# A change to a kernel

A Trainium2 kernel in Tile. Each change is traced through the code before it is run; then its result is given, and at the end why.

## The inputs

From the reference program:

~~~python
D_MODEL = 1024
BATCH = 1
SEQ = 512
DEPTH = 2
HEAD_DIM = 64
N_MEM_HEADS = 4
MEM_WIDTH = N_MEM_HEADS * HEAD_DIM
SEQ_WIDTH = D_MODEL - MEM_WIDTH
N_MEM = 256
ROPE_THETA = 10000.0
DSA_HEADS = SEQ_WIDTH // HEAD_DIM
IDX_HEADS = 8
IDX_DIM = 64
DSA_MAX_TOPK = 256
SPARSE_Q_BLOCK = 32
GLA_HEADS = 4
GLA_DV = SEQ_WIDTH // GLA_HEADS
GLA_DK = GLA_DV // 2
GLA_GATE_RANK = 16
GLA_TAU = 16.0
GLA_CHUNK = 64
N_GROUPS = 4
EXPERTS_PER_GROUP = 8
EXPERT_TOPK = 2
EXPERT_FF = 256
ALPHA = (2 * DEPTH) ** 0.25
BETA = (8 * DEPTH) ** -0.25
LN_EPS = 1e-5
RMS_EPS = 1e-6
N_DSA_LAYERS = (DEPTH + 1) // 2
N_GLA_LAYERS = DEPTH // 2
DSA_SPLITS = [SEQ_WIDTH, SEQ_WIDTH, SEQ_WIDTH, IDX_HEADS * IDX_DIM, IDX_DIM, IDX_HEADS, MEM_WIDTH]
GLA_SPLITS = [GLA_HEADS * GLA_DK, GLA_HEADS * GLA_DK, SEQ_WIDTH, SEQ_WIDTH, GLA_GATE_RANK, MEM_WIDTH]
DSA_IN_WIDTH = sum(DSA_SPLITS)
GLA_IN_WIDTH = sum(GLA_SPLITS)
kernel_name = "hybrid_dsa_gla_memory_hmoe_deepnorm"
~~~

The reference program's inputs, by name, type and shape:

~~~text
x: float32 [1, 512, 1024]
mem: float32 [1, 256, 1024]
positions: int32 [1, 512]
dsa_w_in: float32 [1, 1024, 3144]
dsa_idx_k_g: float32 [1, 64]
dsa_idx_k_b: float32 [1, 64]
gla_w_in: float32 [1, 1024, 2576]
gla_w_gate: float32 [1, 16, 384]
gla_b_gate: float32 [1, 384]
gla_norm_g: float32 [1, 192]
w_mem_kv: float32 [2, 1024, 512]
w_out: float32 [2, 1024, 1024]
ln1_g: float32 [2, 1024]
ln1_b: float32 [2, 1024]
ln2_g: float32 [2, 1024]
ln2_b: float32 [2, 1024]
moe_w_group: float32 [2, 1024, 4]
moe_b_group: float32 [2, 4]
moe_w_router: float32 [2, 4, 1024, 8]
moe_b_router: float32 [2, 4, 8]
moe_w13: float32 [2, 4, 8, 1024, 512]
moe_w2: float32 [2, 4, 8, 256, 1024]
~~~

## The kernel

This version passes the check below. Parts that the changes do not touch are left out, as marked.

~~~python
import itertools
import math
from contextlib import ExitStack, contextmanager, nullcontext
import numpy as np
import concourse.bass as bass
import concourse.tile as tile
from concourse import mybir
from concourse._compat import with_exitstack
F32 = mybir.dt.float32
F32R = mybir.dt.float32r
BF16 = mybir.dt.bfloat16
I32 = mybir.dt.int32
# ... lines 13 to 16 left out
S = 512
NT = S // P
D = 1024
KD = D // P
# ... lines 21 to 28 left out
NE = 32
FF = 256
CAP = 64
QE = 4
# ... lines 33 to 105 left out
class Block:
# ... lines 107 to 118 left out
    def free(self):
        self.arena.put(self)
class Arena:
# ... lines 122 to 131 left out
    def get(self, n, low=False):
# ... lines 133 to 135 left out
        for lo, hi in zip(edge[::2], edge[1::2]):
            for i in sorted({*range(lo, hi - u + 1, u), *range(hi - u, lo - 1, -u)}):
# ... lines 138 to 140 left out
        if best is None:
            raise MemoryError(f"{n} of {self.room()} free")
# ... lines 143 to 162 left out
class Ring:
    def __init__(self, arena, n, count):
        self.blocks = arena.many(count, n)
    def next(self):
        self.blocks.append(self.blocks.pop(0))
        return self.blocks[-1]
    def free(self, n=None):
        for _ in range(n or len(self.blocks)):
            self.blocks.pop(0).free()
# ... lines 172 to 196 left out
class Trunk:
# ... lines 198 to 207 left out
        self.ar = Arena(self.nc, ARENA)
# ... lines 209 to 242 left out
    def split(self, raw, hi, lo, eng=None):
        self.nc.scalar.activation(hi, raw, AF.Copy)
        (eng or self.nc.vector).tensor_sub(lo, raw, hi.bitcast(F32))
    def split_piece(self, view, n, q, kp=2, to=None):
        if not to and self.place in INPL:
# ... lines 248 to 250 left out
        hi, lo = to or (self.ar.get(kp * n), self.ar.get(kp * n))
        self.split(raw.v(kp * n), hi.v(kp * n, dt=F32R), lo.v(kp * n, dt=F32R))
        raw.free()
        return hi, lo, n, kp
    def split_later(self, view, n, q, kp):
        raw = self.ar.get(kp * n)
        self.nc.sync.dma_start(raw.v(kp, n), view[:, kp * q:kp * (q + 1), :])
        def rest():
            hi = self.ar.get(kp * n)
            self.split(raw.v(kp * n), hi.v(kp * n, dt=F32R), raw.v(kp * n, dt=F32R))
            return hi, raw, n, kp
# ... lines 262 to 264 left out
    def piece(self, pieces, k, c0=0, c1=None):
        hi, lo, n, kp = pieces[k // pieces[0][3]]
        at = (k % kp) * n + c0
        w = (n if c1 is None else c1) - c0
        return hi.v(w, dt=F32R, at=at), lo.v(w, dt=F32R, at=at)
    def free_pieces(self, pieces):
        for hi, lo, _, _ in pieces:
            hi.free()
            lo.free()
# ... lines 274 to 288 left out
        nc.vector.tensor_copy(self.before_b, self.c("before"))
# ... lines 290 to 299 left out
    def load_norms(self, layer):
        self.rows = self.ar.get(D, low=True)
        for j, n in enumerate(self.NORMS):
            self.nc.sync.dma_start(self.rows.v(D)[32 * j:32 * j + 1], self.ins[n][layer][None, :])
# ... lines 304 to 306 left out
    def rope_tables(self):
# ... lines 308 to 344 left out
        tmp.free()
# ... lines 346 to 415 left out
    def attend_start(self):
        self.pr, self.pt = Ring(self.ar, 512, 3), Ring(self.ar, 512, 4)
    def attend_end(self):
        self.pr.free()
        self.pt.free()
# ... lines 421 to 511 left out
    def clear(self, Y, quarter):
# ... lines 513 to 516 left out
        zb.free()
    def dsa_layer(self, Y):
        nc, tc, ar = self.nc, self.tc, self.ar
# ... lines 520 to 544 left out
        qms, kds = Ring(ar, 256, 4), Ring(ar, P, 4)
# ... lines 546 to 574 left out
        for b in (kgb, qms, kds):
            b.free()
# ... lines 577 to 600 left out
        memory = self.mem_attention(qmT, kmT, vm, mix)
# ... lines 602 to 610 left out
        for half in range(2):
# ... lines 612 to 614 left out
            if half:
                run(choice)
                run(memory)
                for b in (self.rope_b, qiT_b, kiT_b, acc_b, qmT_b, kv_b):
                    b.free()
# ... lines 620 to 637 left out
        for b in (qT_b, kT_b, v_b, bias_b):
            b.free()
# ... lines 640 to 655 left out
    def post_mixer(self, layer, mix, xsrc, mixer):
        nc, ar, wk = self.nc, self.ar, self.wk
# ... lines 658 to 660 left out
        xb = ar.many(NT, D)
        for i in range(NT):
            nc.sync.dma_start(xb[i].v(D), xsrc[:, i, :])
        N = 256
        st = wk.tile([P, NT, D // N, 6], F32, name="lst", bufs=1)
        def project(c, i, w):
# ... lines 667 to 669 left out
            xa = xb[i].v(N, at=c * N)
            nc.vector.scalar_tensor_tensor(xa, xa, ALPHA, ps[:, :N], op0=OP.mult, op1=OP.add)
            nc.vector.bn_stats(st[:, i, c, :], xa)
        def norm(i):
            x = xb[i].v(D)
# ... lines 675 to 681 left out
        def turn(i):
            x = xb[i].v(D)
# ... lines 684 to 690 left out
        def logits(i):
            x, xT = xb[i].v(D), xTs[i]
# ... lines 693 to 696 left out
            self.copy_act(hi[i], x)
            nc.gpsimd.tensor_sub(lo[i], x, hi[i].bitcast(F32))
# ... lines 699 to 727 left out
        for c in range(done, NC):
# ... lines 729 to 739 left out
            hb, hi, lo = [], [], [b.v(D, dt=F32R) for b in xb]
            self.prefetch(layer)
            with self.in_order():
                for i in range(NT + 3):
                    if i < NT:
                        project(c, i, w)
                        norm(i)
                        for b in mix.tiles[i]:
                            b.free()
                        hb.append(ar.get(D))
                        hi.append(hb[i].v(D, dt=F32R))
# ... lines 751 to 759 left out
        for h, l in mix.cols.values():
            h.free()
            l.free()
        return xb, hb, hi, lo
# ... lines 764 to 915 left out
    def expert_hidden(self, xe, e4, w13):
        nc, wk = self.nc, self.wk
        h = self.mm([P, 512])
        for k in range(KD):
            w = w13(k)
            for c in range(2):
                nc.tensor.matmul(h[c * CAP:(c + 1) * CAP, 0:256], xe[k][:, e4 * CAP:(e4 + 1) * CAP],
                                 w[:, c * 256:(c + 1) * 256], start=(k == 0), stop=(k == KD - 1))
        sa = wk.tile([P, P], F32, name="sa")
        nc.scalar.activation(sa, h[:, 0:P], AF.Silu)
        nc.vector.tensor_mul(sa, sa, h[:, P:2 * P])
        t = self.transposes([sa])
        aT = wk.tile([P, P], F32, name="aT", bufs=3)
        nc.vector.tensor_copy(aT, t[:, 0, :])
        return aT
    def gather(self, q, hi, lo, meanwhile=()):
        nc, wk = self.nc, self.wk
        W = QE * CAP
        oh = wk.tile([P, NT, W], F32R, name="oh", bufs=1)
        for i, n in ((0, 2), (2, 1), (3, 1)) if not q else ((0, 2), (2, 2)):
            ins = nc.vector.tensor_tensor(oh[:, i:i + n].rearrange("p i (e c) -> p i e c", e=QE),
                                          self.c("iota")[:, None, None, 0:CAP].to_broadcast([P, n, QE, CAP]),
                                          self.slm[:, i:i + n, q * QE:(q + 1) * QE, None].to_broadcast([P, n, QE, CAP]),
                                          OP.is_equal)
        if meanwhile:
            with self.tc.issue_after(ins.ins):
                for f in meanwhile:
                    f()
        xe = [v[:, k] for v in (self.xe.next().v(KD // 2, W) for _ in range(2)) for k in range(KD // 2)]
        def products(k, tiles=range(NT)):
            for i in tiles:
                for part in (hi, lo):
                    nc.tensor.matmul(pss[k // 2][:, k % 2, :], part[i][:, k * P:(k + 1) * P], oh[:, i, :],
                                     start=(i == 0 and part is hi), stop=(i == NT - 1 and part is lo))
        pss = {}
        for k2 in range(KD // 2):
            if k2 not in pss:
                pss[k2] = self.mm([P, 2, W])
            ps = pss[k2]
            if q or k2 > 1:
                products(2 * k2)
                products(2 * k2 + 1)
            elif k2 == 0:
                pss[1] = self.mm([P, 2, W])
                for tiles in (range(NT - 1), (NT - 1,)):
                    products(0, tiles)
                    products(2, tiles)
                products(1)
                products(3)
            for kk in range(2):
                k = 2 * k2 + kk
                g, b = self.gT[:, 0, k:k + 1], self.gT[:, 1, k:k + 1]
                if kk:
                    nc.scalar.activation(xe[k], ps[:, kk, :], AF.Identity, bias=b, scale=g)
                else:
                    nc.vector.tensor_scalar(xe[k], ps[:, kk, :], g, b, op0=OP.mult, op1=OP.add)
        pi = self.pv([P, QE // 2, 2, 3])
        for j in range(QE // 2):
            e = q * QE + 2 * j
            for i in range(NT):
                nc.tensor.matmul(pi[:, j], oh[:, i, 2 * j * CAP:2 * (j + 1) * CAP], self.V[:, i, e:e + 2, :],
                                 start=(i == 0), stop=(i == NT - 1))
        val = self.sm.tile([P, QE // 2, 3], F32, name="val")
        for s in range(2):
            nc.vector.tensor_copy(val[s * CAP:(s + 1) * CAP], pi[s * CAP:(s + 1) * CAP, :, s, :])
        wt = self.sm.tile([P, QE // 2], F32, name="wts")
        nc.vector.tensor_add(wt, val[:, :, 1], val[:, :, 2])
        tmp = self.sm.tile([P, QE // 2], F32, name="slt")
        if q < NE // QE - UNG:
            nc.vector.tensor_scalar(tmp, val[:, :, 0], 0.5, 8192.0, op0=OP.is_lt, op1=OP.mult)
            idx = self.sm.tile([P, QE // 2], I32, name="idx")
            nc.vector.scalar_tensor_tensor(idx, val[:, :, 0], -1.0, tmp, op0=OP.add, op1=OP.add)
            return xe, wt, idx
        nc.vector.tensor_scalar(tmp, val[:, :, 0], S + 0.5, -float(S), op0=OP.is_gt, op1=OP.mult)
        nc.vector.tensor_add(tmp, tmp, val[:, :, 0])
        return xe, wt, tmp
    def moe(self, layer, hi, lo, hb, xb, Y, done):
        nc, wk, ar = self.nc, self.wk, self.ar
        NQ = NE // QE
        scat = []
        got, spread = self.gather(0, hi, lo, (self.routing_rows,)), []
        for q in range(NQ):
# ... lines 998 to 1015 stand in the diff
                    for s in range(2):
                        e4 = 2 * j + s
                        w = self.loaded.pop((layer, q * QE + e4))
                        aTs.append(self.expert_hidden(xe, e4, w[1].__getitem__))
                        ws.append(w)
                        for blk in w[0][0]:
                            blk.free()
                        if last and FILL == 0:
                            fill(2 * s)
                            fill(2 * s + 1)
# ... lines 1026 to 1031 stand in the diff
                if local:
                    yb = (ar.get(D), ar.get(D))
                    yh, yl = (b.v(D, dt=F32R) for b in yb)
                else:
                    ys = wk.tile([P, D], F32, name="ys", tag="ys")
                for c in range(2):
                    y = self.pv([P, 512])
                    for f in range(2):
                        for s in range(2):
                            nc.tensor.matmul(y[s * CAP:(s + 1) * CAP, :], aTs[s][:, f * CAP:(f + 1) * CAP],
                                             ws[s][2][2 * f + c], start=(f == 0), stop=(f == 1))
                    cs = slice(c * 512, (c + 1) * 512)
                    if local:
                        nc.scalar.activation(yh[:, cs], y, AF.Copy, scale=wt[:, j:j + 1])
                        nc.vector.scalar_tensor_tensor(yl[:, cs], y, wt[:, j:j + 1], yh[:, cs].bitcast(F32),
                                                       op0=OP.mult, op1=OP.subtract)
                    else:
                        nc.scalar.activation(ys[:, cs], y, AF.Copy, scale=wt[:, j:j + 1])
                for w in ws:
                    for blk in w[0][1]:
                        blk.free()
                if local:
                    ohb = ar.get(S)
                    oh = ohb.v(S, dt=F32R)
                    nc.vector.tensor_scalar(oh, self.c("iota"), idx[:, j:j + 1], None, op0=OP.is_equal)
                    spread.append((oh, yh, yl, (ohb, *yb)))
                    if q == NQ - 2 and j == 0:
                        continue
                    self.combine(layer, hb, spread, done if last else None)
                    for _, _, _, bs in spread:
                        for b in bs:
                            b.free()
                    spread = []
                    continue
                if (q, j) == OVF_AT:
                    self.overflow(layer, hi, lo, Y)
                st = nc.gpsimd.indirect_dma_start(
                    out=Y, out_offset=bass.IndirectOffsetOnAxis(ap=idx[:, j:j + 1], axis=0),
                    in_=ys, in_offset=None, bounds_check=2 * S - 1, oob_is_err=False)
                for s in scat:
                    self.tc.declare_no_dep(st.ins, s.ins, reason="rows of other slots")
                scat.append(st)
    def overflow(self, layer, hi, lo, Y):
        nc, tc, wk = self.nc, self.tc, self.wk
        bs = self.ar.many(2, 512)
        ob = self.ar.get(2048)
        count = nc.values_load(self.novf[0:1, 0:1], min_val=0, max_val=MAXBLK - 1)
        with tc.For_i(0, count, 1) as n:
            e = nc.values_load(self.ovf_e[0:1, bass.ds(n, 1)], engines=[mybir.EngineType.SP], min_val=0, max_val=NE - 1)
            pm = wk.tile([P, 3, NT], F32, name="opm", bufs=1)
            off = wk.tile([P, 1], F32, name="oof", bufs=1)
            nc.sync.dma_start(pm.rearrange("p a i -> p (a i)"), self.ovf_pm[bass.ds(e, 1)].rearrange("o p i -> p (o i)"))
            nc.sync.dma_start(off, self.ovf_off[0:1, bass.ds(n, 1)].to_broadcast([P, 1]))
            w13, w2 = (lambda k, src=src: self.load_rows(src, k, bs[k % 2])[0] for src in self.expert_rows(layer, e))
            nc.vector.tensor_scalar(pm[:, 0, :], pm[:, 0, :], off, None, op0=OP.subtract)
            oh = ob.v(NT, CAP)
            for i in range(NT):
                nc.vector.tensor_scalar(oh[:, i, :], self.c("iota")[:, 0:CAP], pm[:, 0, i:i + 1], None, op0=OP.is_equal)
            xe = [ob.v(CAP, at=256 + k * CAP) for k in range(KD)]
            ps = self.mm([P, KD, CAP])
            for k in range(KD):
                for i in range(NT):
                    for part in (hi, lo):
                        nc.tensor.matmul(ps[:, k, :], part[i].bitcast(F32)[:, k * P:(k + 1) * P], oh[:, i, :],
                                         start=(i == 0 and part is hi), stop=(i == NT - 1 and part is lo))
            for k in range(KD):
                nc.vector.tensor_scalar(xe[k], ps[:, k, :], self.gT[:, 0, k:k + 1], self.gT[:, 1, k:k + 1],
                                        op0=OP.mult, op1=OP.add)
            pi = self.pv([P, 512])
            for i in range(NT):
                nc.tensor.matmul(pi[:CAP, 0:2], oh[:, i, :], pm[:, 1:3, i], start=(i == 0), stop=(i == NT - 1))
            val = wk.tile([CAP, 2], F32, name="oval", bufs=1)
            nc.vector.tensor_copy(val, pi[:CAP, 0:2])
            big = wk.tile([CAP, 1], F32, name="obig", bufs=1)
            nc.vector.tensor_scalar(big, val[:, 0:1], 0.5, 8192.0, op0=OP.is_lt, op1=OP.mult)
            idx = wk.tile([CAP, 1], I32, name="oidx", bufs=1)
            nc.vector.scalar_tensor_tensor(idx, val[:, 0:1], -1.0, big, op0=OP.add, op1=OP.add)
            ys = wk.tile([P, D], F32, name="ys", tag="ys")
            aT = self.expert_hidden(xe, 0, w13)
            for c in range(2):
# ... lines 1112 to 1119 left out
        for blk in (*bs, ob):
            blk.free()
    def residual(self, layer, hb, xb):
        nc, ar = self.nc, self.ar
        gb = ar.get(D), ar.get(D)
        g, b = gb[0].v(D), gb[1].v(D)
        self.spread_norm("ln1_g", g)
        self.spread_norm("ln1_b", b)
        nc.gpsimd.tensor_scalar(b, b, ALPHA, None, op0=OP.mult)
        for i in range(NT):
            x = hb[i].v(D)
            nc.vector.tensor_add(x, hb[i].v(D, dt=F32R).bitcast(F32), xb[i].v(D, dt=F32R).bitcast(F32))
            nc.vector.scalar_tensor_tensor(x, x, ALPHA, g, op0=OP.mult, op1=OP.mult)
            nc.gpsimd.tensor_add(x, x, b)
        for blk in (*gb, *xb):
            blk.free()
    def read_back(self, Y, hb):
        nc, ar = self.nc, self.ar
# ... lines 1138 to 1141 left out
        def add(i):
            x, y = hb[i].v(D), yb[i].v(2, D)
# ... lines 1144 to 1151 left out
            if not YPE[i]:
                yb[i].free()
        self.yb = yb
        return add
    def combine(self, layer, hb, spread, done):
        nc, ar, sm = self.nc, self.ar, self.sm
        if done:
# ... lines 1159 to 1162 left out
            self.rows.free()
            sqb = ar.get(D)
        st = {}
        def add(i):
            x = hb[i].v(D)
# ... lines 1168 to 1179 left out
            if pe:
                self.yb[i].free()
# ... lines 1182 to 1243 left out
        for blk in (*hb, gb, sqb):
            blk.free()
    def gla_x(self):
        nc = self.nc
        xT = [(self.ar.get(4 * S), self.ar.get(4 * S), S, 4) for _ in range(2)]
        def fill(i, x2):
            for h in range(2):
                t = self.transposes([x2[:, (4 * h + j) * P:(4 * h + j + 1) * P] for j in range(4)])
                hi, lo = (b.v(4, S, dt=F32R)[:, :, i * P:(i + 1) * P] for b in xT[h][:2])
                self.copy_act(hi, t)
                nc.vector.tensor_sub(lo, t, hi.bitcast(F32))
        return xT, fill
    def gla_layer(self, x, kv, Y):
        nc, ar, wk = self.nc, self.ar, self.wk
# ... lines 1258 to 1294 left out
        az_b.free()
        a1T_b.free()
# ... lines 1297 to 1309 left out
        memory = self.mem_attention(qmT, kmT, vm, mix)
# ... lines 1311 to 1314 left out
        qmT_b.free()
        kv_b.free()
# ... lines 1317 to 1321 left out
        gt_b.free()
# ... lines 1323 to 1359 left out
        for b in (kT_b, qT_b, bT_b):
            b.free()
# ... lines 1362 to 1384 left out
        kl_b.free()
# ... lines 1386 to 1390 left out
    def gla_out(self, mix, atT, v, qb, st, sr, blocks):
# ... lines 1392 to 1430 left out
        for b in blocks:
            b.free()
    def gla_intra(self, kT, qT, bT, atT):
        nc, ar = self.nc, self.ar
        nc.gpsimd.memset(atT, 0.0)
        ad_b = ar.get(GH * NT * 32)
        ad = ad_b.v(GH * NT, 32)
        nc.gpsimd.memset(ad, 0.0)
        sizes = (64, 32, 16, 8, 4, 2, 1, 0)
        room = [ar.get(GH * S) for _ in range(IBUF)]
        def factors(li, B):
            f_b = room[li % IBUF]
            f = f_b.v(GH, S, parts=GDK)
            halves = lambda t: t.rearrange("p h (n u b) -> p (h n) u b", u=2, b=B)
            bv, fv, kv, qv = (halves(t) for t in (bT, f, kT, qT))
            n = GH * S // (2 * B)
            ref = bv[:, :, 0, B - 1:B].to_broadcast([GDK, n, B])
            nc.vector.tensor_sub(fv[:, :, 0, :], ref, bv[:, :, 0, :])
            nc.vector.tensor_sub(fv[:, :, 1, :], bv[:, :, 1, :], ref)
            nc.scalar.activation(f, f, AF.Exp)
            nc.gpsimd.tensor_mul(fv[:, :, 0, :], fv[:, :, 0, :], kv[:, :, 0, :])
            nc.vector.tensor_mul(fv[:, :, 1, :], fv[:, :, 1, :], qv[:, :, 1, :])
            return f
        def products(li, B, kk, qq):
            if B == 64:
                pps = [self.sc([64, 2, NT, 64]) for _ in range(2)]
                for h in range(GH):
                    for i in range(NT):
                        nc.tensor.matmul(pps[h // 2][:, h % 2, i, :], kk[:, h, i * P:i * P + 64],
                                         qq[:, h, i * P + 64:(i + 1) * P], start=True, stop=True)
                for a, pp in enumerate(pps):
                    nc.vector.tensor_copy(atT[0:64, 2 * a:2 * a + 2, :, 64:128], pp)
            elif B == 32:
                ps = self.sc([P, GH, NT, 32])
                for h in range(GH):
                    for i in range(NT):
                        for c in (0, 2):
                            o = i * P + c * 32
                            nc.tensor.matmul(ps[c * 32:(c + 1) * 32, h, i, :], kk[:, h, o:o + 32],
                                             qq[:, h, o + 32:o + 64], start=True, stop=True)
                for c in (0, 2):
                    nc.vector.tensor_copy(atT[c * 32:(c + 1) * 32, :, :, (c + 1) * 32:(c + 2) * 32],
                                          ps[c * 32:(c + 1) * 32])
            else:
                ps = self.sc([P, GH, NT, 32])
                for h in range(GH):
                    for i in range(NT):
                        for c in range(4):
                            o = i * P + c * 32
                            nc.tensor.matmul(ps[c * 32:(c + 1) * 32, h, i, :], kk[:, h, o:o + 32],
                                             qq[:, h, o:o + 32], start=True, stop=True)
                nc.vector.copy_predicated(ad, self.masks[:, li - 2, None, :].to_broadcast([P, GH * NT, 32]),
                                          ps.rearrange("p h i b -> p (h i) b"))
        waiting = []
        for li, B in enumerate(sizes):
            f = factors(li, B) if B else None
            waiting.append((li, B, kT if f is None else f, qT if f is None else f))
            if len(waiting) == IBUF:
                products(*waiting.pop(0))
            yield
        for w in waiting:
            products(*w)
            yield
        for b in room:
            b.free()
        for c in range(4):
            self.copy_act(atT[c * 32:(c + 1) * 32, :, :, c * 32:(c + 1) * 32].rearrange("p h i b -> p (h i) b"),
                          ad[c * 32:(c + 1) * 32])
        ad_b.free()
        self.dump("atT", atT)
    def run(self):
        nc = self.nc
        self.pools()
        self.nload, self.loaded = [0, 0], {}
        self.later, self.part = [], None
        xsrc = self.ins["x"].rearrange("(i p) d -> p i d", p=P)
        x2d = self.dram.tile([S, D], F32, name="x2d")
        Y = [self.dram.tile([2 * S, D], F32, name="Y", tag=f"Y{layer}") for layer in range(2)]
        self.place = 0
        with self.phase("dsa"):
            mix, mixer = self.dsa_layer(Y[0])
# ... lines 1512 to 1519 stand in the diff
            with self.phase(f"moe{layer}"):
                if layer:
                    def done(i, x):
                        nc.scalar.dma_start(self.out[i * P:(i + 1) * P, :], x)
                else:
                    def done(i, x):
                        if not i:
                            self.next = self.gla_x()
                        self.next[1](i, x)
                        nc.scalar.dma_start(x2d[i * P:(i + 1) * P, :], x)
                self.moe(layer, hi, lo, hb, xb, Y[layer], done)
            if self.stop == f"x2_{layer}":
                return
            if layer == 0:
                self.place = 1
                with self.phase("gla"):
                    mix, mixer = self.gla_layer(self.next[0], self.kv, Y[1])
                xsrc = x2d.rearrange("(i p) d -> p i d", p=P)
@with_exitstack
def trunk_kernel(ctx: ExitStack, tc: tile.TileContext, ins, out, dbg=None, stop=None):
    Trunk(ctx, tc, ins, out, dbg, stop).run()
def layout(inp):
    f = lambda a: np.ascontiguousarray(a)
    g = {k: np.asarray(v) for k, v in inp.items()}
    x, mem = g["x"][0], g["mem"][0]
    r = {
        "x": f(x),
        "xT": f(x.T.reshape(KD, P, S).transpose(1, 0, 2)),
        "memT": f(mem.T.reshape(KD, P, NMEM).transpose(1, 0, 2)),
        "pos": f(g["positions"][0].reshape(NT, P).T),
        "consts": f(CONSTS),
    }
    for n in ("dsa_w_in", "dsa_idx_k_g", "dsa_idx_k_b", "gla_w_in", "gla_norm_g", "w_mem_kv", "w_out",
              "ln1_g", "ln1_b", "ln2_g", "ln2_b"):
        r[n] = f(g[n])
    r["ln1T"] = f(np.stack([g["ln1_g"], g["ln1_b"]], 1).reshape(2, 2, KD, P).transpose(0, 3, 1, 2))
    r["wg"] = f(np.concatenate([g["gla_w_gate"][0], g["gla_b_gate"]], 0))
    wr = np.concatenate([g["moe_w_group"], g["moe_w_router"].transpose(0, 2, 1, 3).reshape(2, D, NE)], 2)
    r["wr"] = f(wr.reshape(2, KD, P, 36).transpose(0, 2, 1, 3))
    r["br"] = f(np.concatenate([g["moe_b_group"], g["moe_b_router"].reshape(2, NE)], 1))
    w13 = g["moe_w13"].reshape(2, NE, KD, P, 2, 2, P)
    r["w13"] = f(w13.transpose(0, 1, 3, 2, 5, 4, 6).reshape(2, NE, P, KD, 512))
    r["w2"] = f(g["moe_w2"].reshape(2, NE, 2, P, D).transpose(0, 1, 3, 2, 4))
    return r
def build(nc, arrays, dbg_shapes=None, stop=None):
    ins = {n: nc.dram_tensor("in_" + n, a.shape, mybir.dt.from_np(a.dtype), kind="ExternalInput").ap()
           for n, a in arrays.items()}
    out = nc.dram_tensor("out_0_dram", (S, D), F32, kind="ExternalOutput").ap()
    dbg = {n: nc.dram_tensor("dbg_" + n, s, F32, kind="ExternalOutput").ap() for n, s in (dbg_shapes or {}).items()}
    with tile.TileContext(nc) as tc:
        trunk_kernel(tc, ins, out, dbg, stop)
def kernel(**inputs):
    import concourse.bacc as bacc
    from concourse.bass_utils import run_bass_kernel_spmd
    nc = bacc.Bacc("TRN2", target_bir_lowering=False, num_devices=1)
    arrays = layout(inputs)
    build(nc, arrays)
    r = run_bass_kernel_spmd(nc, [{"in_" + n: a for n, a in arrays.items()}], core_ids=[0])
    return r.results[0]["out_0_dram"].reshape(1, S, D)
~~~

## The check

Each version is built for the chip and then run in the instruction-level simulator with its race detector on. The run must end, and the outputs must be finite and agree with the reference within bounds. A version can fail by a data race, a semaphore race, a deadlock, NaN or inf, wrong values, a read of memory that it has not written, or a refusal by the build. The simulator fills memory that was never written with NaN and refuses most reads of bytes that still belong to an earlier tile. Tile gives a tile its slot at its first write; tiles of one tag take their slots in the order in which the code first writes them, while other ready work may be reordered; a deadlock over slots is found when the kernel is built.

## Change 1, to the kernel above

~~~diff
--- before.py
+++ after.py
@@ -998,18 +998,14 @@
             xe, wt, idx = got
             for j in range(QE // 2):
                 aTs, ws = [], []
-                if j == 1 and q + 1 < NQ:
-                    got = self.gather(q + 1, hi, lo)
                 if (q, j) == KV_AT and not layer and not KV1A:
                     self.kv = run(self.mem_kv(1))
                 if (q, j) == LIST_AT:
                     self.overflow_list()
-                if q == NQ - 1 and j == 0:
-                    self.xe.free(2)
                 late = j == 1 and q + 2 == NQ
+                if (q, j) == (NQ - 3, 1):
+                    self.load_norms(layer)
                 self.prefetch(layer, *([D, D] if late else KEEP.get((q, j), ())))
-                if late:
-                    self.residual(layer, hb, xb)
                 last = q == NQ - 1 and j == QE // 2 - 1
                 fill = self.read_back(Y, hb) if last else None
                 with self.in_order() if last and FPIN else nullcontext():
@@ -1026,6 +1022,10 @@
                     if last and FILL == 1:
                         for i in range(NT):
                             fill(i)
+                if j == 1 and q + 1 < NQ:
+                    got = self.gather(q + 1, hi, lo)
+                if late:
+                    self.residual(layer, hb, xb)
                 if last:
                     self.xe.free()
                 local = q >= NQ - UNG
@@ -1512,8 +1512,7 @@
         for layer in range(2):
             with self.phase(f"post{layer}"):
                 xb, hb, hi, lo = self.post_mixer(layer, mix, xsrc, mixer)
-                self.xe = Ring(self.ar, D, 4)
-                self.load_norms(layer)
+                self.xe = Ring(self.ar, D, 2)
                 self.prefetch(layer)
             if self.stop == f"route{layer}":
                 return
~~~

### Trace

1. The diff, hunk by hunk.
   - `moe`, removed: `gather(q + 1, ...)` before the experts of j == 1; `self.xe.free(2)` at (NQ-1, 0); `residual` right after `prefetch`.
   - `moe`, added: `load_norms(layer)` at (NQ-3, 1), ahead of that trip's `prefetch`. It takes one arena block of D words.
   - `moe`, second part: `gather` and then `residual` now follow the hidden products of j == 1, ahead of `if last: self.xe.free()`.
   - `run`: the `xe` ring goes from four blocks of D to two, and `load_norms` leaves the post phase.

2. Ring arithmetic. W = QE * CAP = 256, and `self.xe.next().v(KD // 2, W)` covers 4 * 256 = 1024 words, exactly D. One gather calls `next()` twice, so it uses both blocks, and every gather now writes the same two. Does gather(q+1) destroy columns that q still needs?
   - q = 0: gather(0) fills A and B. j = 0 reads columns 0..127 (e4 = 0, 1) and j = 1 reads 128..255 (e4 = 2, 3), both in `expert_hidden`. Only then does gather(1) write A and B.
   - q = 3 repeats this.
   - q = 7 makes no further gather.
   After the hidden products, only `aTs`, `ws`, `wt` and `idx` are used, never `xe`. The values are safe in program order.

3. On the machine, TensorE reads `xe` while ScalarE (`activation(xe[k]...)`) and VectorE (`tensor_scalar(xe[k]...)`) overwrite it. The writes come later in the code and touch the same block bytes, so Tile records a write-after-read edge and emits the semaphore. Could that wait form a cycle? The hidden matmuls need the old `xe`, `w13` and a PSUM slot, none of which comes from the new gather. The edge points backwards only; the price is lost overlap.

4. Small tiles. `aT` has `bufs=3`; two are made before gather(q+1), and gather creates no `aT`. `oh` has `bufs=1`, and its previous readers are the earlier gather's matmuls, all written earlier. `val`, `wts`, `slt` and `idx` of q+1 are still allocated before `wt[:, 1:2]` and `idx[:, 1:2]` of q are read, so two generations must coexist, the same lifetime demand as before the move. `h` in `expert_hidden` and `pss` in gather both come from `mm`; `h` is consumed by Silu and `tensor_mul` before gather asks for its banks, so no held bank blocks a later one.

5. Does `residual` spoil the one-hot source? It writes `x = hb[i].v(D)`, the bytes of `hi`, and afterwards frees `xb`, the bytes of `lo`. At (6, 1), gather(7) reads `hi` and `lo` first and `residual` comes second, in the new text too. The overflow call also reads `hi` and `lo`, but lies behind the `local` `continue`. `OVF_AT` is among the left-out lines; likely overflow is at q <= 5, ahead of (6, 1).

6. Norm rows: who writes them before the first read? `load_norms` at (5, 1) allocates `self.rows` and starts the DMAs. Printed uses are `spread_norm("ln1_g", g)` and `spread_norm("ln1_b", b)` in `residual` at (6, 1) and the later `self.rows.free()` in `combine`. For layer 1 a fresh block is taken at its own (5, 1), after layer 0 freed its own. gather uses `gT`, which no printed line ties to `load_norms`; lines 304 to 306 are left out. By the printed lines the load precedes its readers.

7. Space. Before: 4D + D = 5D from the post phase until (7, 0), then 3D. Now: 2D until (5, 1), then 3D, so fixed demand never grows. Could prefetch consume the room that `load_norms` needs? The trip (5, 0) has just released two experts' `w[0][0]` and `w[0][1]`, 6144 words each by the FF and D shapes, against the 1024 wanted.

8. Later room. `residual` wants 2D; `prefetch` at (6, 1) keeps `[D, D]`, and the hidden products have since freed more. `gb` and four `xb` blocks return before the local `yb` and `ohb` requests. At (7, 0) no 2D is returned, and an earlier greedy prefetch may already have used it. `prefetch`, `KEEP`, `ARENA` and the placement rule are left out; a changed block layout could fragment the arena for `read_back` or `gla_x`. That remains possible, not shown.

9. Weighing. The riskiest access is gather(q+1) overwriting the sole `xe` pair; moving it below `aTs.append(self.expert_hidden(...))`, with Tile's write-after-read tracking, closes it. The remaining exposure is arena layout, where a failure would be a build-time `MemoryError`. The forecast is a pass.

Verdict before the run: it passes the check (chance of passing: 79 in 100).

### Result

The version passed the check.

## Why change 1 passed

A near version read memory that it had not written, or went out of bounds:

~~~text
RuntimeError: Attempt to read data for sbuf tensor blk274_4052 (id: 769) accessed memory that's potentially conflicting with
  - blk420_6353 (line 131, id: 1059)
~~~

From that version to this one:

~~~diff
--- before.py
+++ after.py
@@ -1007,6 +1007,4 @@
                     self.load_norms(layer)
                 self.prefetch(layer, *([D, D] if late else KEEP.get((q, j), ())))
-                if late:
-                    self.residual(layer, hb, xb)
                 last = q == NQ - 1 and j == QE // 2 - 1
                 fill = self.read_back(Y, hb) if last else None
@@ -1027,4 +1025,6 @@
                 if j == 1 and q + 1 < NQ:
                     got = self.gather(q + 1, hi, lo)
+                if late:
+                    self.residual(layer, hb, xb)
                 if last:
                     self.xe.free()
~~~

The order that could most easily have broken is `residual` against the last gather. In `post_mixer`, `hi` is a view of the `hb` blocks and `lo` a view of the `xb` blocks. `residual` rewrites `x = hb[i].v(D)` in place and ends with `for blk in (*gb, *xb): blk.free()`. At (6, 1), `gather(7, hi, lo)` multiplies both parts. The change moved that gather below the hidden products; here `residual` was moved below it as well, so the parts are read before they are overwritten and released.

The near version left `residual` right after `prefetch`, ahead of the gather. Its run stopped on a read of `blk274_4052` as potentially conflicting with `blk420_6353`. The message does not name the pair's roles; likely the first is the view `hi` of an `hb` block, and the second the view `x = hb[i].v(D)` of the same bytes, which `residual` had written. The rewritten `hb` would have fed changed values as `hi`. The kernel before the change kept the order too: its gather stood above `residual`.

The second tight place is the two-block `xe` ring. Its overwrite stands after `aTs.append(self.expert_hidden(...))`, so every reader of the old columns is earlier in the code and Tile orders the pair.

The deciding rule, that the simulator refuses most reads through a view of a block whose bytes were last written under another name, comes from the code and the message.

On a chip. No chip run of this version is shown, and a pass in the simulator leaves that open.

The trace in hindsight. Step 5 decided it: it identified `hb` with `hi` and `xb` with `lo`, and found that gather(7) "reads `hi` and `lo` first and `residual` comes second". That is the exact order that the near version lacks. Step 2 closed the smaller ring.



The result settles step 8's doubt about arena layout, which rested on the left-out `prefetch`, `KEEP`, `ARENA` and placement lines: nothing ran out of space. It also settles step 6's doubt over whether `gT` depends on `load_norms`, left open by unprinted lines, as far as the simulator checks values.

To carry over. When a reader is moved later past code that rewrites or frees blocks in place, find every view of those blocks under other names, here `hi` over `hb` and `lo` over `xb`, and check that the last such read still comes before the rewrite and the free.
